# A change to a kernel

A Trainium2 kernel in raw Bass. Each change is traced through the code before it is run; then its result is given, and at the end why.

## The inputs

From the reference program:

~~~python
D_MODEL = 1024
BATCH = 1
SEQ = 512
DEPTH = 1
MIX_WIDTH = D_MODEL
MLSTM_WIDTH = D_MODEL // 2
MLSTM_HEADS = 4
MLSTM_HEAD_DIM = MLSTM_WIDTH // MLSTM_HEADS
CHUNK = 64
CONV_WIDTH = 4
POOL_WIDTH = MIX_WIDTH - MLSTM_WIDTH
POOL_WINDOWS = (2, 4, 8, 16)
POOL_GROUP = POOL_WIDTH // len(POOL_WINDOWS)
N_IN = 4 * MLSTM_WIDTH + 2 * MLSTM_HEADS + POOL_WIDTH
MEM_LEN = 256
XATTN_HEADS = 4
XATTN_HEAD_DIM = D_MODEL // XATTN_HEADS
N_EXPERTS = 16
N_GROUPS = 4
EXPERTS_PER_GROUP = N_EXPERTS // N_GROUPS
TOP_K = 2
D_EXPERT = D_MODEL // 4
MOE_BLOCK = 128
DEEPNORM_ALPHA = (2 * DEPTH) ** 0.25
DEEPNORM_BETA = (8 * DEPTH) ** -0.25
LN_EPS = 1e-5
GRID_W = 64
CTX_LEN = 256
N_MIXERS = 3
HY_ORDER = 2
HY_FILTER_WIDTH = 64
HY_EMB_DIM = 33
HY_INNER_MLPS = 2
HY_DECAY_TARGET = 1e-2
HY_SHORT_DECAY_PCT = 0.3
HY_LONG_DECAY_PCT = 1.5
RW_HEAD_DIM = 64
RW_HEADS = D_MODEL // RW_HEAD_DIM
RW_DECAY_LORA = max(32, int(round(1.8 * D_MODEL ** 0.5 / 32)) * 32)
RW_GN_EPS = 64e-5
def setup_inputs(seed=0):
    out = dict(first_inputs(seed))
    for name, value in second_inputs(seed + 1).items():
        if name != "x":
            out[name + "_2"] = value
    return out
def setup_inputs(seed=0):
    import zlib
    import numpy as np
    out = dict(_drawn_inputs(seed))
    spreads = {}
    factors = {'b_i': 64.0,
     'head_norm_g': 4.231,
     'router_bias': 2.877,
     'ln_moe_b': 2.857,
     'hy_b_in_2': 3.639,
     'hy_conv_b_2': 3.456,
     'hy_f_b1_2': 2.795,
     'hy_f_freq_2': 8.0,
     'hy_b_out_2': 3.732,
     'pool_scale': 3.311}
    for name, (base, spread) in spreads.items():
        noise = np.random.default_rng([zlib.crc32(name.encode()), seed]).standard_normal(out[name].shape)
        drawn = base * np.exp(spread * noise) if base else spread * noise
        out[name] = __import__('jax').numpy.asarray(drawn.astype(out[name].dtype))
    for name, factor in factors.items():
        out[name] = (out[name] * factor).astype(out[name].dtype)
    return out
~~~

## The kernel

This version passes the check below. Parts that the changes do not touch are left out, as marked.

~~~python
from contextlib import ExitStack
import numpy as np
import concourse.bass as bass
from concourse import mybir
P = 128
D = 1024
KD = D // P
S = 512
ST = S // P
MEM = 256
HEADS = 4
DH = 128
# ... lines 13 to 145 left out
class Count:
# ... lines 147 to 151 left out
    def inc(self, ins, by=1):
        ins.then_inc(self.sem, by)
# ... lines 154 to 165 left out
def build(nc, ins, out):
    with ExitStack() as ctx:
        def sb(name, shape):
            return ctx.enter_context(nc.sbuf_tensor(name, shape, F32))
        def sem(name):
            return ctx.enter_context(nc.semaphore(name))
        def under(name, shape):
            with nc.sbuf_tensor(name, shape, F32) as tensor:
                return tensor
        def part(name, shape):
            return ctx.enter_context(nc.sbuf_tensor(name, shape, F32R))
# ... lines 177 to 179 left out
        f_high = part("features_high_part", [P, KD, S])
        arena = under("arena", [P, 6, KD * S])
# ... lines 182 to 184 left out
        mean_w = sb("mean_w", [P, P])
# ... lines 186 to 203 left out
        place_of = ctx.enter_context(nc.sbuf_tensor("place_of", [P, 2, ST], mybir.dt.int32))
# ... lines 205 to 224 left out
        def region(r, at=0, tiles=KD, width=S):
            return arena[:, r, at:at + tiles * width].rearrange("p (k n) -> p k n", k=tiles)
# ... lines 227 to 302 left out
        moe1_w = ins["moe1"].rearrange("g (m u) p n -> (g m) u p n", u=3)
        pos = region(5)
        h2 = region(4)
        u_hy = [region(1), region(2), region(3)]
        h2_low, z_low = low_region(4), low_region(1)
# ... lines 308 to 439 left out
        s_back = [sem(f"rows_back{t}") for t in range(ST)]
        s_cmb = sem("experts_summed")
        s_spec = sem("last_spectrum_done")
        s_rowv, s_rown = sem("row_inverse_var"), sem("rows_normal")
        s_plast = sem("last_pos_added")
        s_rowe = sem("rows_emptied_by_dve")
        s_pos = sem("pos_in")
        s_px = sem("pos_added")
# ... lines 448 to 467 left out
        def _(sp):
# ... lines 469 to 471 left out
            def load(src, columns=WIDE, held=None):
# ... lines 473 to 477 left out
                if held is None:
                    sp.dma_start(dst, src).then_inc(arrived[slot_], 16)
                else:
                    sp.dma_start(dst, src, cond=held).then_inc(arrived[slot_], 16)
# ... lines 482 to 484 left out
            def modulation_in(u):
# ... lines 486 to 490 left out
                sp.dma_start(mod_in[b].rearrange("p k n -> p (k n)"), ins["stream"][BASE["mod"] + u])\
                    .then_inc(s_min[b], 16)
            half = UNIT // 2
            sp.dma_start(x[:, 0:2, :], ins["x"][:, 0:2, :]).then_inc(s_x[0], 16)
            sp.dma_start(ring[:, 0, 0:half], ins["stream"][BASE["in"]][:, 0:half]).then_inc(s_first, 16)
            sp.dma_start(x[:, 2:4, :], ins["x"][:, 2:4, :]).then_inc(s_x[1], 16)
            sp.dma_start(ring[:, 0, half:UNIT], ins["stream"][BASE["in"]][:, half:UNIT]).then_inc(arrived[0], 16)
            used.n += 1
            turn[0] += 1
            sp.dma_start(x[:, 4:8, :], ins["x"][:, 4:8, :]).then_inc(s_x[2], 16)
            small = [(vec[:], ins["vecs"]), (wgate_in, ins["wgate"]), (gbias[:], ins["gbias"]),
                     (poolw, ins["poolw"]), (pool16[:], ins["pool16"]),
                     (router[:], ins["router"]), (rbias[:], ins["rbias"].broadcast_to([P, NE])),
                     (lower[:], ins["lower"][:, 0:EPG, 0:EPG].broadcast_to([P, EPG, EPG]))]
            load(ins["stream"][BASE["in"] + 1])
            for dst, src in small:
                sp.dma_start(dst, src).then_inc(s_vec, 16)
            load(ins["stream"][BASE["in"] + 2])
            modulation_in(0)
            load(ins["stream"][BASE["in"] + 3])
            modulation_in(1)
            modulation_in(2)
            load(ins["stream"][BASE["in"] + 4])
            for half in range(2):
                at = slice(HW * half, HW * half + HW)
                sp.dma_start(fvec[at, :], ins["fvecs"]).then_inc(s_net, 16)
                sp.dma_start(fw1[:, at], ins["fw1"]).then_inc(s_net, 16)
                sp.dma_start(fw2[:, :, at], ins["fw2"]).then_inc(s_net, 16)
            sp.dma_start(zfeat, zfeat_const).then_inc(s_net, 16)
            for u in range(RING, 14):
# ... lines 521 to 523 left out
                load(ins["stream"][BASE["in"] + (IN_ORDER[u] if u < len(IN_ORDER) else u)])
# ... lines 525 to 527 left out
            sp.dma_start(mem_t, ins["mem"]).then_inc(s_mem, 16)
            for u in range(16):
                load(ins["stream"][BASE["xkv"] + u])
# ... lines 531 to 546 left out
            def filter_in():
                sp.wait_ge(s_lno, 2 * KD)
                for a in range(2):
                    sp.dma_start(arena_low[2][:, UNIT * a:UNIT * a + UNIT].bitcast(F32), tap_const[a])\
                        .then_inc(s_tapin, 16)
                for half in range(2):
                    at = slice(HW * half, HW * half + HW)
                    sp.dma_start(fw3[at, :], ins["fw3"][:, UNIT * half:UNIT * half + UNIT]).then_inc(s_tapin, 16)
                sp.dma_start(arena_low[5][:, 3584:3584 + QC].bitcast(F32), signs_const).then_inc(s_tapin, 16)
                window_in(0)
                window_in(1)
            for p in range(PAIRS + 1):
                if p == FIRST_SPILL:
                    sp.wait_ge(s_spill, 1)
                if p in (5, 9):
                    q = 2 if p == 5 else 3
                    sp.wait_ge(s_tapw, 2 * (q - 1))
                    window_in(q)
                if p < PAIRS:
                    who = [expert(p, e) for e in range(experts_of(p))]
                    for half in range(2):
                        for e in range(experts_of(p)):
                            load(moe1_w[who[e][0], half], held=who[e][1])
                if p == 1:
                    filter_in()
                if p:
                    was = [expert(p - 1, e) for e in range(experts_of(p - 1))]
                    for e in range(experts_of(p - 1)):
                        load(moe1_w[was[e][0], 2], held=was[e][1])
            sp.wait_ge(s_used, used.at())
            arrived, turn[0] = s_arrived, phase_a
            sp.wait_ge(s_back[1], 32)
            sp.dma_start(pos, ins["pos"]).then_inc(s_pos, 16)
            sp.wait_ge(s_back[ST - 1], 32)
            for u in range(12):
                load(ins["stream"][BASE["hyin"] + u])
                if u == RING + 1:
                    sp.wait_ge(s_px, ST - 1)
                    sp.wait_ge(s_plast, 1)
                    for a in range(2):
                        sp.dma_start(arena_low[5][:, UNIT * a:UNIT * a + UNIT].bitcast(F32), fold_const[a]).then_inc(s_tab, 16)
            def spectrum_in(i):
                order, q = i // QUARTERS, i % QUARTERS
                sp.dma_start(ring[:, 6 + i % 2, :].rearrange("p (r n) -> p r n", r=8),
                             ins["spectra"][2 * (q // 2) + order, :, :, QC * (q % 2):QC * (q % 2) + QC])\
                    .then_inc(s_kin[i % 2], 16)
            def hyout_in(u):
                sp.dma_start(ring[:, HYOUT_SLOT[u], :], ins["stream"][BASE["hyout"] + u]).then_inc(s_hyo[u], 16)
                used.n += 1
            sp.wait_ge(s_used, uses_through(HYIN_END - 2))
            sp.wait_ge(s_kst, 16 * CHUNKS)
            spectrum_in(0)
            sp.dma_start(ring[:, BACK_SLOT, :], back_const).then_inc(s_tab, 16)
            sp.wait_ge(s_used, uses_through(HYIN_END - 1))
            spectrum_in(1)
            hyout_in(0)
            for i in range(2, CHUNKS):
                sp.wait_ge(s_by, i - 1)
                spectrum_in(i)
            sp.wait_ge(s_if, 2 * (CHUNKS - 1))
            hyout_in(1)
            hyout_in(2)
            sp.wait_ge(s_if, 2 * CHUNKS)
            hyout_in(3)
            sp.wait_ge(s_z1, CHUNKS)
            arrived, turn[0] = s_arrived2, 0
            with sp.Fori(0, NE // 2) as i:
                used.enter(i, 24)
                for name in ("w1", "w3"):
                    for k in range(KD // 2):
                        for e in range(2):
                            if name == "w1" and 2 * k + e in freed_by:
                                sp.wait_ge(s_used, uses_through(freed_by[2 * k + e]))
                            rows_ = ins[name][2 * i + e, 2 * k:2 * k + 2].rearrange("a p n -> (a p) n")
                            load(rows_.rearrange("(p a) n -> p (a n)", a=2))
                for k in range(KD // 2 - 1):
                    for e in range(2):
                        rows_ = ins["w2"][2 * i + e, 2 * k:2 * k + 2].rearrange("a p n -> (a p) n")
                        load(rows_.rearrange("(p a) n -> p (a n)", a=4))
                last_rows = [ins["w2"][2 * i + e, KD - 2:KD].rearrange("a p n -> (a p) n")
# ... lines 627 to 636 left out
        def _(pool):
            pool.memset(ones[:], 1.0).then_inc(s_const, 1)
            pool.memset(mean_w[:], 1.0 / D).then_inc(s_const, 1)
# ... lines 640 to 685 left out
                      allow_small_or_imprecise_dtypes=True).then_inc(s_const, 1)
            def block_in(p):
                held = CAP * experts_of(p)
                pool.indirect_dma_start(x_blk[p % 2][0:held, :], None, x_rows,
                                        bass.IndirectOffsetOnAxis(ap=row_of[0:held, TURN_OF[p]:TURN_OF[p] + 1],
                                                                  axis=0))\
                    .then_inc(s_xblk[p % 2], 16)
            def fold_sum(f):
                pool.wait_ge(s_eo, 2 * f + 2)
                pool.tensor_tensor(tap_fold[:, 0], even_odd[:, :, 0:2, :], even_odd[:, :, 2:4, :], ALU.add)\
                    .then_inc(s_folds, 1)
            pool.wait_ge(s_rows, 1)
            pool.wait_ge(s_xrow, 16 * ST)
            block_in(0)
            block_in(1)
            fold_sum(0)
            for p in range(PAIRS):
                if p + 2 < PAIRS:
                    pool.wait_ge(s_used, TURN["hyin"] + first_up(p) + 1)
                    block_in(p + 2)
                for f in ending_at(p):
                    if f + 1 < CHUNKS:
                        fold_sum(f + 1)
            pool.wait_ge(s_spec, 1)
            pool.wait_ge(s_place, 1)
            for r in range(2):
                pool.wait_ge(s_yst[r], 16 * (PAIRS // 2 + r))
# ... lines 713 to 719 stand in the diff
                at = slice(P * t, P * t + P)
                if t < 2:
                    pool.wait_ge(s_ea, ROWS_BACK + 2 * t + 2)
                else:
                    pool.wait_ge(s_rowe, 2)
                pool.tensor_tensor(x[:, :, at], x[:, :, at], pos[:, :, at], ALU.add).then_inc(s_px, 1)
            for i in range(CHUNKS):
                kc, ks = by_kc[i % 2], by_ks[i % 2]
                pool.wait_ge(s_by, i + 1)
                pool.tensor_copy(kc[0:1, 0, 1, :], ks[0:1, 0, 1, :]).then_inc(s_fix, 1)
                pool.wait_ge(s_fix, 2 * i + 1)
                pool.memset(ks[0:1, 0, :, :], 0.0).then_inc(s_fix, 1)
                pool.wait_ge(s_fix, 2 * i + 2)
                pool.tensor_tensor(kc[:, :, 0, :], kc[:, :, 0, :], ks[:, :, 1, :], ALU.subtract).then_inc(s_k, 1)
                if i < CHUNKS - 1:
                    pool.tensor_tensor(ks[:, :, 0, :], ks[:, :, 0, :], kc[:, :, 1, :], ALU.add).then_inc(s_k, 1)
            pool.wait_ge(s_ea, ROOT_ROWS + 1)
            pool.wait_ge(s_aff, 1)
            for k in range(KD):
                pool.tensor_tensor(region(2)[:, k, :], region(2)[:, k, :], r_rows, ALU.mult).then_inc(s_lnm, 1)
        @block.tensor
        def _(pe):
            bk_a = Banks(psum, [0, 1, 2, 3], s_ma, s_ea)
            bk_d = Banks(psum, [4, 5, 6, 7], s_md, s_ed)
            unit_no = Count(s_used)
            turn = [0]
            owed = []
            arrived = s_arrived
# ... lines 748 to 751 left out
            def mm(o, lhs, rhs, start, stop, ends=None, tr=False):
                if tr:
                    ins_ = pe.transpose(o, lhs, rhs)
                else:
                    ins_ = pe.matmul(o, lhs, rhs, start=start, stop=stop)
                if ends is not None:
                    ends.filled.inc(ins_)
                elif owed:
                    ins_.then_inc(owed.pop(0), 1)
                return ins_
# ... lines 762 to 802 left out
            def project(units, high, low, b, n=S, fresh=0, halves=False, busy=0, then=lambda u: None,
                        ahead=lambda u, j: None):
                for u in range(units):
                    if u == 0 and fresh:
                        w = split_unit(not halves)
                        o = [begin(b), begin_next(b)]
                        keep_busy(o[0], busy)
                        for k in range(KD):
                            if halves and k == 0:
                                pe.wait_ge(s_fwlo, 1)
                            if halves and k == KD // 2:
                                pe.wait_ge(s_wlo, low_parts.n)
                            if k < fresh:
                                tiles_split[0] += 1
                                pe.wait_ge(s_flo, tiles_split[0])
                            for j in range(2):
                                at = slice(COLS * k + P * j, COLS * k + P * j + P)
                                product(o[j][:, 0:n], [w_[:, at] for w_ in w], [high[:, k, :], low[:, k, :]],
                                        k == 0, k == KD - 1, b)
                        used()
                        then(u)
                        continue
                    w = split_unit()
                    for j in range(COLS // P):
                        ahead(u, j)
                        o = begin(b)
                        for k in range(KD):
                            at = slice(COLS * k + P * j, COLS * k + P * j + P)
                            product(o[:, 0:n], [w_[:, at] for w_ in w], [high[:, k, :], low[:, k, :]],
                                    k == 0, k == KD - 1, b)
                    used()
                    then(u)
# ... lines 835 to 845 left out
            def to_tokens(src):
                for t in range(ST):
                    for half in range(2):
                        o = begin(bk_a)
                        for n in range(4):
                            mm(o[:, P * n:P * n + P], src[:, 4 * half + n, P * t:P * t + P], ident[:], True, True,
                               bk_a if n == 3 else None, tr=True)
            def keep_busy(o, n):
                for _ in range(n):
                    mm(o[:, 0:P], ones[:], mean_w[:], True, True)
# ... lines 856 to 858 left out
            def token_means(src, ready, first=0, each=0):
# ... lines 860 to 862 left out
                for k in range(KD):
# ... lines 864 to 866 left out
                    for t in range(ST):
                        mm(o[32 * t:32 * t + 32, 0:P], mean_w[:, 0:32], src[:, k, P * t:P * t + P], k == 0,
# ... lines 869 to 876 left out
            def layer_norm(src, sq, ready, means=token_means):
                means(src, ready)
# ... lines 879 to 920 left out
            project(4, f_high, x_low, bk_d, fresh=KD, halves=True, busy=12, then=after_qk)
            project_tok(2, f_high, x_low, ST, bk_a, then=after_v)
            note["u"] = bk_a.filled.n
            project(2, f_high, x_low, bk_a, then=lambda u: modulation(8 + 2 * u))
# ... lines 925 to 942 left out
            project(2, f_high, x_low, bk_a, then=after_gates)
# ... lines 944 to 993 left out
            for last in range(2):
                for n in range(4):
                    for i, k in enumerate(MIXERS):
# ... lines 997 to 1002 left out
                        product(mix_o[n], [w_[:, at:at + P] for w_ in mix_w[n // 2]],
                                [f_high[:, k, :], mixed_low[:, k, :]], i == 0, i == KD - 1, bk_m)
# ... lines 1005 to 1011 left out
            project(2, f_high, mixed_low, bk_d, then=lambda u: modulation(MOD_EARLY + 2 + 2 * u, bk_d))
# ... lines 1013 to 1026 left out
            project(4, mem_high, mem_low, bk_a, MEM, fresh=2)
# ... lines 1028 to 1030 left out
            project(4, f_high, x1_low, bk_a, fresh=KD)
# ... lines 1032 to 1058 left out
            project(4, f_high, o_x_low, bk_d, fresh=KD)
            layer_norm(region(2), region(3), summed)
            def router_logits(m, src, ready, b):
# ... lines 1062 to 1064 left out
                for k in range(KD):
                    ready(k)
                    for t in range(ST):
                        last = k == KD - 1 and t == ST - 1
                        mm(o[:, NE * t:NE * t + NE], src[:, k, P * t:P * t + P], router[:, m, k, :], False, last,
# ... lines 1070 to 1187 left out
            def sums(f):
# ... lines 1189 to 1196 left out
            def mean_of_bias():
                o = begin(bk_d)
                pe.wait_ge(s_rtab, 1)
                mm(o[:, 0:1], mean_w[:], route[:, 5, 0:1], True, True)
                mm(o[:, 0:1], mean_w[:], route[:, 5, 0:1], True, True, bk_d)
# ... lines 1202 to 1219 left out
            for p in range(1, PAIRS - 1):
# ... lines 1221 to 1228 left out
                for f in ending_at(p):
                    sums(f)
                    taps(f + 1)
                if p == 4:
                    mean_of_bias()
                if p == 6:
                    router_sums()
                    columns_paired()
            up(PAIRS - 1)
            spectrum(CHUNKS - 1, 0)
            hidden_turned(PAIRS - 1)
            down(PAIRS - 2)
            down(PAIRS - 1)
            spectrum(CHUNKS - 1, 1)
            owed.append(s_spec)
            sums(CHUNKS - 1)
            for _ in range(PADS):
                o = begin(bk_a)
                mm(o[:, 0:1], ident[:], ones[:, 0:1], True, True)
                mm(o[:, 0:1], ident[:], ones[:, 0:1], True, True, bk_a)
            assert not owed
            arrived, turn[0] = s_arrived, phase_a
            assert bk_a.filled.n == ROWS_BACK, bk_a.filled.n
            def rows_turned(t, spare):
                keep_busy(spare, 36 if t == 0 else 7)
                pe.wait_ge(s_rown, t + 1)
                for half in range(2):
                    o = begin(bk_a)
                    for j in range(4):
                        n = 4 * half + j
                        mm(o[:, P * j:P * j + P], x_tok[:, t, P * n:P * n + P], ident[:], True, True,
                           bk_a if j == 3 else None, tr=True)
            def tile_sums(o, src, t):
                for k in range(KD):
                    mm(o[32 * t:32 * t + 32, 0:P], mean_w[:, 0:32], src[:, k, P * t:P * t + P], k == 0,
                       k == KD - 1, bk_d if k == KD - 1 and t == ST - 1 else None)
            def tile_means(t):
                if t < ST - 1:
                    pe.wait_ge(s_px, t + 1)
                else:
                    pe.wait_ge(s_plast, 1)
                tile_sums(means_o, x, t)
            def tile_squares(t):
                pe.wait_ge(s_lnq, KD * ln_no[0] + 2 * t + 2)
                tile_sums(squares_o, region(2), t)
            for t in range(ST - 1):
                rows_turned(t, begin_next(bk_d))
            means_o, squares_o = begin(bk_d), begin_next(bk_d)
            tile_means(0)
            pe.wait_ge(s_ed, bk_d.filled.at(3 - len(bk_d.banks)))
            rows_turned(ST - 1, bk_d.bank(2))
            tile_means(1)
            tile_squares(0)
            tile_squares(1)
            tile_means(2)
            tile_means(ST - 1)
            tile_squares(2)
            tile_squares(ST - 1)
            ln_no[0] += 1
            pe.wait_ge(s_ed, bk_d.filled.at(-1))
            along_rows(ln_stat[:, 0, :])
            along_rows(ln_stat[:, 1, :], lambda: pe.wait_ge(s_rstd, HEADS + ln_no[0]), 6)
            note["u_hy"] = bk_a.filled.n
            bk_t = Banks(psum, [0, 1], s_tf, s_te)
            bk_i = Banks(psum, [2, 3], s_if, s_ie)
            bk_f = bk_d
            def fold_turned(i):
                pe.wait_ge(s_fold, i + 1)
                for a in range(2):
                    o = begin(bk_t)
                    for k in range(2):
                        for m in range(2):
                            mm(o[:, QC * k + P * m:QC * k + P * m + P], folded[i % 2][:, m, a, P * k:P * k + P],
                               ident[:], True, True, bk_t if k == 1 and m == 1 else None, tr=True)
            def forward(i):
                pe.wait_ge(s_te, 2 * i + 2)
                for j in range(4):
                    o = begin(bk_f)
                    odd, r = j // 2, j % 2
                    for cs in range(2):
                        part = odd ^ cs
                        for k in range(2):
                            product(o[:, QC * cs:QC * cs + QC],
                                    [f[:, 2 * cs + odd, k, P * r:P * r + P] for f in fold_table],
                                    [z[:, part, k, :] for z in z_parts(i)],
                                    k == 0, k == 1, bk_f if cs == 1 else None)
            def inverse(i):
                pe.wait_ge(s_k, 2 * i + 2)
                c, s_ = by_kc[i % 2], by_ks[i % 2]
                for m in range(2):
                    o = begin(bk_i)
                    for pq in range(2):
                        for r in range(2):
                            mm(o[:, QC * pq:QC * pq + QC], c[:, 2 * pq + r, 0, P * m:P * m + P],
                               back_table[:, pq, r, :], r == 0, False)
                        for r in range(2):
                            mm(o[:, QC * pq:QC * pq + QC], s_[:, 2 * (1 - pq) + r, 0, P * m:P * m + P],
                               back_table[:, 3 - pq, r, :], False, r == 1, bk_i if pq == 1 and r == 1 else None)
            def first_fold(u, j):
                if u == 11 and j == 1:
                    pe.wait_ge(s_ea, bk_a.filled.at(-1))
                    fold_turned(0)
            project(12, f_high, h2_low, bk_a, fresh=KD, busy=7, ahead=first_fold)
            pe.wait_ge(s_te, 2)
            fold_turned(1)
            pe.wait_ge(s_tab, 16 * 3)
            for i in range(CHUNKS):
                forward(i)
                if i == 0:
                    read(bk_a)
                elif i + 1 < CHUNKS:
                    fold_turned(i + 1)
                if i:
                    inverse(i - 1)
            inverse(CHUNKS - 1)
            note["hyout"] = bk_a.filled.n
            assert bk_a.filled.n % 4 == 0
            def inverse_emptied(u):
                if u == 0:
                    pe.wait_ge(s_ie, 2 * CHUNKS)
            project(4, f_high, z_low, bk_a, fresh=KD, then=inverse_emptied)
            token_means(region(2), lambda k: pe.wait_ge(s_res, k + 1))
            read(bk_d)
            along_rows(ln_stat[:, 0, :])
            keep_busy(begin(bk_a), 4)
            sums = [begin(bk_d), begin_next(bk_d)]
            for k in range(KD + 1):
                if k < KD:
                    pe.wait_ge(s_lnc, KD * ln_no[0] + k + 1)
                    for t in range(ST):
                        mm(sums[0][32 * t:32 * t + 32, 0:P], tab[:, 0, k, :], region(2)[:, k, P * t:P * t + P], k == 0,
                           k == KD - 1, bk_d if k == KD - 1 and t == ST - 1 else None)
                if k:
                    pe.wait_ge(s_lnq, KD * ln_no[0] + k)
                    for t in range(ST):
                        mm(sums[1][32 * t:32 * t + 32, 0:P], tab[:, 1, k - 1, :], region(5)[:, k - 1, P * t:P * t + P],
# ... lines 1365 to 1481 left out
            for k in range(KD + 1):
                for n, (src, done) in enumerate(((x, k), (region(3), k - 1))):
# ... lines 1484 to 1489 left out
                    for t in range(ST):
                        last = done == KD - 1 and t == ST - 1
                        mm(stats[n][32 * t:32 * t + 32, 0:P], mean_w[:, 0:32], src[:, done, P * t:P * t + P],
# ... lines 1493 to 1497 left out
        def _(act):
# ... lines 1499 to 1512 left out
            def split(units=1):
                for _ in range(units):
                    n = high_parts.n
                    if n < HYIN_END:
                        act.wait_ge(s_arrived[n % RING], 16 * (n // RING + 1))
                    else:
                        act.wait_ge(s_hyo[n - HYIN_END], 16)
                    if n >= HIGH:
                        act.wait_ge(s_used, uses_through(n - HIGH))
                    high_parts.inc(act.activation(w_high[n % HIGH][:], ring[:, split_slot(n), :], ACT.Copy))
            def high(dst, src, func=ACT.Copy, **more):
                act.activation(dst, src, func, **more).then_inc(s_fhi, 1)
# ... lines 1525 to 1533 left out
            def scale_out(cen, gain, shift, dst, parted=False, then=lambda k: None):
                for k in range(KD):
# ... lines 1536 to 1538 left out
                    if parted:
                        high(f_high[:, k, :], cen[:, k, :], ACT.Identity, bias=shift(k), scale=gain(k))
                    then(k)
                ln_no[0] += 1
            def rstd(dst, src):
                inv_var[0] += 1
                act.wait_ge(s_rv, inv_var[0])
                act.activation(dst, src, ACT.Sqrt).then_inc(s_rstd, 1)
# ... lines 1547 to 1561 left out
            for k in range(2):
                high(f_high[:, k, :], x[:, k, :])
# ... lines 1564 to 1567 left out
            for k in range(2, 4):
                high(f_high[:, k, :], x[:, k, :])
# ... lines 1570 to 1572 left out
            for k in range(4, KD):
                high(f_high[:, k, :], x[:, k, :])
# ... lines 1575 to 1643 left out
            for h in range(HEADS):
                if h + 1 < HEADS:
                    exps(h + 1)
                if h == 0:
                    for g in range(4):
                        act.wait_ge(s_ed, note["pool_out"] + g + 1)
                        high(f_high[:, 4 + g, :], mixed[:, 4 + g, :])
# ... lines 1651 to 1655 left out
                if h:
                    act.wait_ge(s_ho, h)
                    high(f_high[:, h - 1, :], mixed[:, h - 1, :])
            act.wait_ge(s_ho, HEADS)
            high(f_high[:, HEADS - 1, :], mixed[:, HEADS - 1, :])
# ... lines 1661 to 1706 left out
            for h in range(HEADS):
# ... lines 1708 to 1711 left out
                for n in range(2):
                    o = take()
                    high(f_high[:, 2 * h + n, :], o)
# ... lines 1715 to 1751 left out
            def spectrum_out(f, odd):
# ... lines 1753 to 1756 left out
                if odd and f + 1 < CHUNKS:
                    act.wait_ge(s_ea, bk.emptied.at())
                    q, order = f // 2, f % 2
                    act.dma_start(ins["spectra"][2 * (q // 2) + order, :, :, QC * (q % 2):QC * (q % 2) + QC],
# ... lines 1761 to 1781 left out
            for n in range(PADS):
                o = take()
                if n == PADS - 1:
                    bk.emptied.inc(act.activation(tiny[0:1, 0, 7:8], o[0:1, 0:1], ACT.Copy), PADS)
            act.activation(tiny[0:1, 0, 6:7], zero[0:1, :], ACT.Sqrt)
            def normal_rows(t):
                over, shift = row_stat(t, 14), row_stat(t, 15)
                act.wait_ge(s_rowv, t + 1)
                step.inc(act.activation(over, over, ACT.Sqrt))
                act.wait_ge(s_astep, step.at())
                step.inc(act.activation(shift, shift, ACT.Copy, scale=over))
                act.wait_ge(s_astep, step.at())
                act.activation(x_tok[:, t, :], x_tok[:, t, :], ACT.Identity, bias=shift, scale=over).then_inc(s_rown, 1)
            def rows_out(t, half):
                o = take()
                for n in range(4):
                    k = 4 * half + n
                    ins_ = act.activation(x[:, k, P * t:P * t + P], o[:, P * n:P * n + P], ACT.Identity,
                                          bias=vcol("ln_moe_b", k), scale=vcol("ln_moe_g", k))
                return ins_
            def squares_of(t):
                if t < ST - 1:
                    act.wait_ge(s_px, t + 1)
                else:
                    act.wait_ge(s_plast, 1)
                for half in range(2):
                    tiles = slice(4 * half, 4 * half + 4)
                    act.activation(region(2)[:, tiles, P * t:P * t + P], x[:, tiles, P * t:P * t + P], ACT.Square)\
                        .then_inc(s_lnq, 1)
            normal_rows(0)
            for t in range(2):
                normal_rows(t + 1)
                for half in range(2):
                    bk.emptied.inc(rows_out(t, half))
            normal_rows(ST - 1)
            squares_of(0)
            bk.filled.n += 2
            step.inc(rows_out(ST - 1, 0))
            bk.filled.n += 1
            note["last_rows"] = step.at()
            f = CHUNKS - 1
            act.dma_start(ins["spectra"][2 * (f // 4) + f % 2, :, :, QC * (f // 2 % 2):QC * (f // 2 % 2) + QC],
                          k_out.rearrange("p a j n -> p (a j) n")).then_inc(s_kst, 16)
            act.wait_ge(s_rowe, 3)
            bk.emptied.inc(act.activation(tiny[0:1, 0, 7:8], zero[0:1, :], ACT.Copy), 4)
            squares_of(1)
            split()
            squares_of(2)
            squares_of(ST - 1)
            rstd(ln_stat[:, 1, :], ln_stat[:, 1, :])
            scale_out(region(1), lambda k: modp[:, 8 + k:9 + k], lambda k: modc[:, k:k + 1], h2, True)
            act.wait_ge(s_kst, 16 * CHUNKS)
            split(2)
            def high_of_fold(i):
                for a in range(2):
                    act.wait_ge(s_tf, 2 * i + a + 1)
                    act.activation(z_parts(i)[0][:, a], psum[:, a, :].rearrange("p (k n) -> p k n", k=2), ACT.Copy)\
                        .then_inc(s_bhi, 1)
            for n in range(3 * KD):
                if n == 3 * KD - 1:
                    high_of_fold(0)
                o = take()
                if n >= 2:
                    act.wait_ge(s_uc, n - 1)
                empty(o, hy_row[:, n % 2, :], bias=vcol("hy_b_in", n))
                if n % 2 == 1 and n < 2 * 9:
                    split()
            for i in range(CHUNKS + 1):
                if i + 1 < CHUNKS:
                    high_of_fold(i + 1)
                if i:
                    order, q = (i - 1) // QUARTERS, (i - 1) % QUARTERS
                    act.wait_ge(s_fold, i)
                    for m in range(2 * q, 2 * q + 2):
                        z = u_hy[0][:, m, :]
                        act.activation(z, z, ACT.Copy, scale=z_gain[:, 8 * order + m:8 * order + m + 1]).then_inc(s_zb, 1)
                    if i == CHUNKS - 2:
# ... lines 1859 to 1862 left out
                    if order:
                        act.wait_ge(s_z1, i)
                        for m in range(2 * q, 2 * q + 2):
                            high(f_high[:, m, :], u_hy[0][:, m, :])
# ... lines 1867 to 1914 left out
        def _(dve):
# ... lines 1916 to 1951 left out
            def split(units=1):
                for _ in range(units):
                    n = low_parts.n
                    slot_ = split_slot(n)
                    dve.wait_ge(s_whi, low_parts.at(1))
                    low_parts.inc(tt(w_low[slot_][:], ring[:, slot_, :], w_high[n % HIGH][:].bitcast(F32),
                                     ALU.subtract))
# ... lines 1959 to 1964 left out
            def low(dst, src, high):
                tiles_split[0] += 1
                dve.wait_ge(s_fhi, tiles_split[0])
                tt(dst, src, high.bitcast(F32), ALU.subtract).then_inc(s_flo, 1)
            def layer_norm(src, cen, eps=LN_EPS, between=lambda: None, inside=lambda: None, low_out=None):
                done(dve.tensor_copy(ln_stat[:, 0, :], take()[:, 0:P]))
                o = take()
                for k in range(KD):
                    tt(cen[:, k, :], src[:, k, :], o, ALU.subtract).then_inc(s_lnc, 1)
# ... lines 1974 to 1990 left out
            for k in range(2):
                low(x_low[:, k, :], x[:, k, :], f_high[:, k, :])
# ... lines 1993 to 1996 left out
            for k in range(2, 4):
                low(x_low[:, k, :], x[:, k, :], f_high[:, k, :])
# ... lines 1999 to 2001 left out
            for k in range(4, KD):
                low(x_low[:, k, :], x[:, k, :], f_high[:, k, :])
# ... lines 2004 to 2136 left out
            for h in range(HEADS):
                if h + 1 < HEADS:
                    weigh(h + 1)
                if h == 0:
                    for g in range(4):
                        low(mixed_low[:, 4 + g, :], mixed[:, 4 + g, :], f_high[:, 4 + g, :])
# ... lines 2143 to 2146 left out
                if h:
                    low(mixed_low[:, h - 1, :], mixed[:, h - 1, :], f_high[:, h - 1, :])
            gated(HEADS - 1)
            low(mixed_low[:, HEADS - 1, :], mixed[:, HEADS - 1, :], f_high[:, HEADS - 1, :])
# ... lines 2151 to 2165 left out
            def low_x1(k):
# ... lines 2167 to 2170 left out
                low(x1_low[:, k, :], x[:, k, :], f_high[:, k, :])
            layer_norm(region(1), region(1), between=lambda: split(5), inside=split, low_out=low_x1)
            split(5)
            def low_o_x(h):
                for n in range(2 * h, 2 * h + 2):
                    dve.wait_ge(s_ea, note["o_x", h] + n % 2 + 1)
                    low(o_x_low[:, n, :], o_x[:, n, :], f_high[:, n, :])
# ... lines 2178 to 2316 left out
            ts(place_of[:].rearrange("p k t -> p (k t)"), own, float(PLACES - 1), ALU.min).then_inc(s_place, 1)
# ... lines 2318 to 2483 left out
            for t in range(ST):
                dve.wait_ge(s_back[t], 32)
                do(stt(x_tok[:, t, :], picked[0][:, t, :], gate_of[:, 0, t:t + 1], x_tok[:, t, :], ALU.mult, ALU.add))
                after()
                stt(x_tok[:, t, :], picked[1][:, t, :], gate_of[:, 1, t:t + 1], x_tok[:, t, :], ALU.mult, ALU.add)\
                    .then_inc(s_cmb, 1)
                dve.wait_ge(s_cmb, t + 1)
                for half in range(2):
                    do(dve.bn_stats(row_stat(t, 6 * half, 6), x_tok[:, t, 512 * half:512 * half + 512]))
                after()
                do(dve.bn_aggr(row_stat(t, 12, 2), row_stat(t, 0, 12)))
                after()
                do(ts(row_stat(t, 15), row_stat(t, 12), -1.0, ALU.mult))
                do(ts(row_stat(t, 14), row_stat(t, 13), LN_EPS, ALU.add))
                after()
                dve.reciprocal(row_stat(t, 14), row_stat(t, 14)).then_inc(s_rowv, 1)
            def rows_out(t, half):
                dve.wait_ge(s_ma, ROWS_BACK + 2 * t + half + 1)
                o = psum[:, (2 * t + half) % 4, :]
                for n in range(4):
                    k = 4 * half + n
                    ins_ = ts(x[:, k, P * t:P * t + P], o[:, P * n:P * n + P], vcol("ln_moe_g", k), ALU.mult,
                              vcol("ln_moe_b", k), ALU.add)
                ins_.then_inc(s_rowe, 1)
            assert ROWS_BACK % 4 == 0
            rows_out(2, 0)
            rows_out(2, 1)
            rows_out(ST - 1, 1)
            at = slice(P * (ST - 1), S)
            dve.wait_ge(s_pos, 16)
            dve.wait_ge(s_rowe, 3)
            dve.wait_ge(s_astep, note["last_rows"])
            tt(x[:, :, at], x[:, :, at], pos[:, :, at], ALU.add).then_inc(s_plast, 1)
            dve.wait_ge(s_px, ST - 1)
            dve.wait_ge(s_plast, 1)
            def low_h2(k):
                dve.wait_ge(s_lno, 2 * KD + k + 1)
                low(h2_low[:, k, :], h2[:, k, :], f_high[:, k, :])
            split()
            means, over, square = ln_stat[:, 0, :], ln_stat[:, 1, :], scratch[:, 0, P:2 * P]
            done(dve.tensor_copy(means, take()[:, 0:P]))
            after_bank()
            do(tt(square, means, means, ALU.mult))
            o = take()
            after()
            done(stt(over, o[:, 0:P], MOD_EPS, square, ALU.add, ALU.subtract))
            after_bank()
            dve.reciprocal(over, over).then_inc(s_rv, 1)
            inv_var[0] += 1
            centre = take()
            cen = region(1)
            for k in range(KD // 2):
                tt(cen[:, k, :], x[:, k, :], centre, ALU.subtract).then_inc(s_lnc, 1)
            spread = None
            for k in range(KD + 2):
                if k < KD:
                    if k == 0:
                        spread = take()
                    dve.wait_ge(s_lnc, KD * ln_no[0] + k + 1)
                    tt(cen[:, k, :], cen[:, k, :], spread, ALU.mult).then_inc(s_lnm, 1)
                if k + KD // 2 < KD:
                    n = k + KD // 2
                    tt(cen[:, n, :], x[:, n, :], centre, ALU.subtract).then_inc(s_lnc, 1)
                if k == KD // 2 - 1:
                    let_go(centre)
                if k == KD - 1:
                    let_go(spread)
                if k >= 2:
                    low_h2(k - 2)
            ln_no[0] += 1
            split(2)
            def fold(i):
                z = u_hy[0][:, 2 * (i % QUARTERS):2 * (i % QUARTERS) + 2, :]
                early, late = z[:, :, 0:HALF], z[:, :, :HALF - 1:-1]
                if i >= 2:
                    dve.wait_ge(s_tf, 2 * (i - 1))
                do(tt(folded[i % 2][:, :, 0, :], early, late, ALU.add))
                tt(folded[i % 2][:, :, 1, :], early, late, ALU.subtract).then_inc(s_fold, 1)
            def low_of_fold(i):
                high_, low_ = z_parts(i)
                for a in range(2):
                    dve.wait_ge(s_bhi, 2 * i + a + 1)
                    dve.tensor_tensor(low_[:, a], psum[:, a, :].rearrange("p (k n) -> p k n", k=2),
                                      high_[:, a].bitcast(F32), ALU.subtract).then_inc(s_te, 1)
            def conv_row(n):
                dst = u_hy[n // KD][:, n % KD, :]
                dve.wait_ge(s_ea, note["u_hy"] + n + 1)
                row = hy_row[:, n % 2, :]
                do(ts(dst, row, vcol("hy_conv_w", 24 + n), ALU.mult, vcol("hy_conv_b", n), ALU.add))
                after()
                do(stt(dst[:, 1:S], row[:, 0:S - 1], vcol("hy_conv_w", n), dst[:, 1:S], ALU.mult, ALU.add))
                after()
                stt(dst[:, 0:S - 1], row[:, 1:S], vcol("hy_conv_w", 48 + n), dst[:, 0:S - 1], ALU.mult, ALU.add)\
                    .then_inc(s_uc, 1)
            for n in range(3 * KD - 1):
                conv_row(n)
                if n % 2 == 1 and n < 2 * 9:
                    split()
                if n == 3 * KD - 3:
# ... lines 2583 to 2619 left out
            def low_of_z(i):
                q = i - QUARTERS
                for m in range(2 * q, 2 * q + 2):
                    low(z_low[:, m, :], u_hy[0][:, m, :], f_high[:, m, :])
# ... lines 2624 to 2735 left out
            def one_hot(first, gated):
                for t in range(ST):
                    for e in range(2):
                        place = slot[:, t, bass.ds(first + e, 1)]
                        at = slice(CAP * e, CAP * e + CAP)
                        if gated:
                            ins_ = ts(onehot_g[:, t, at], iota[:, 1:CAP + 1], place, ALU.is_equal,
                                      aff[:, t, bass.ds(first + e, 1)], ALU.mult)
# ... lines 2744 to 2792 left out
def _constants():
# ... lines 2794 to 2823 left out
    pos = np.concatenate([emb(t // 64), emb(t % 64)], -1)
    pool16 = np.stack([1.0 / np.minimum(np.arange(1, 17), w) for w in POOLW])
    lower = (np.arange(NE)[None, :] < np.arange(NE)[:, None])
    return {
        "dft": np.stack(dft), "last_row": last.reshape(ST, P, P).transpose(1, 0, 2), "zfeat": z.T,
        "window": window, "pos": pos.T.reshape(KD, P, S).transpose(1, 0, 2),
# ... lines 2830 to 2876 left out
def kernel(**inputs):
# ... lines 2878 to 2884 left out
    ins = {name[3:]: nc.dram_tensor(name, v.shape, F32, kind="ExternalInput").ap() for name, v in arrays.items()}
    ins["spectra"] = nc.dram_tensor("in_spectra", (4, P, 8, 512), F32, kind="Internal").ap()
    out = nc.dram_tensor("out", (P, KD, S), F32, kind="ExternalOutput").ap()
    build(nc, ins, out)
# ... lines 2889 to 2891 left out
~~~

## The check

Each version is built for the chip and then run in the instruction-level simulator with its race detector on. The run must end, and the outputs must be finite and agree with the reference within bounds. A version can fail by a data race, a semaphore race, a deadlock, NaN or inf, wrong values, a read of memory that it has not written, or a refusal by the build. The simulator fills memory that was never written with NaN and refuses most reads of bytes that still belong to an earlier tile. The race detector takes semaphore waits and drains, with what follows from them, as order. Queue order serves between TensorE's matmuls and transposes, except in the row-tile case below; on another engine it does not order a compute instruction's write after an earlier compute instruction's read, whatever the distance. It also counts as data races, when nothing orders them, two engines on one PSUM bank and 32-partition quadrant, reads included; two matmuls from different row tiles of one tiling mode into one bank and quadrant; and two Pool instructions in which different Q7 cores both read or both write the same 16 partitions, the cores being counted from each operand's start partition. A wait on an engine's compute instruction covers its earlier compute instructions. Most reads of SBUF or PSUM bytes last written under another tensor's name are refused, padding included.

## Change 1, to the kernel above

~~~diff
--- before.py
+++ after.py
@@ -713,7 +713,8 @@
             for t in range(ST):
                 for k in range(2):
                     pool.indirect_dma_start(picked[k][:, t, :], None, y_places,
-                                            bass.IndirectOffsetOnAxis(ap=place_of[:, k, t:t + 1], axis=0))\
+                                            bass.IndirectOffsetOnAxis(ap=place_of[:, k, t:t + 1], axis=0),
+                                            compute_op=ALU.add)\
                         .then_inc(s_back[t], 16)
             pool.wait_ge(s_pos, 16)
             for t in range(ST - 1):
~~~

### Trace

1. One hunk. In Pool's gather loop, both `pool.indirect_dma_start(picked[k][:, t, :], None, y_places, ...)` calls gain `compute_op=ALU.add`. Source `y_places` (expert output rows), index `place_of[:, k, t:t + 1]`, destinations `picked[0]` and `picked[1]` (one 1024-wide row per partition and t), and `.then_inc(s_back[t], 16)` keep their shapes. The operation on the destination becomes read, add, write instead of write.

2. Is the operand legal? Accumulation during a DMA is tied to the software descriptor generator; the Trainium skill's DMA page gives per-element accumulate to GpSimd only, and this DMA is issued from `pool`. `y_places` reaches the DVE arithmetic with no cast shown. The destination is consumed as float by `stt(...)`. Nothing printed makes the build refuse it.

3. Semaphore counts. For each t there are two DMAs, each +16, so `s_back[t]` ends at 32. DVE has `dve.wait_ge(s_back[t], 32)`, SP has `sp.wait_ge(s_back[1], 32)` and later `sp.wait_ge(s_back[ST - 1], 32)`. The sum of 32 needs both DMAs complete, as before. No count changes, so neither a hang nor a semaphore race comes from this.

4. Do two accumulating DMAs meet on the same bytes? At t=0 the destinations are `picked[0][:, 0, :]` and `picked[1][:, 0, :]`; at t=2, `[:, 2, :]` of each; at t=3, `[:, 3, :]` of each. The eight destinations are distinct by k and t. A destination row is named once per DMA, since the index selects source rows, and a repeated source is allowed. The lost-update hazard among these accumulates therefore does not arise, provided `picked[0]` and `picked[1]` are disjoint; their definition is in lines left out.

5. Does the new read of the destination race with an earlier writer? Pool first passes `pool.wait_ge(s_spec, 1)`, `pool.wait_ge(s_place, 1)` and the two `s_yst` waits. `s_spec` is owed to the first eligible matmul of `sums(CHUNKS - 1)`, so it follows `spectrum(CHUNKS - 1, 1)` on PE. A plain write already had to be ordered after previous writes and reads of those bytes, and a read needs order only after the writes. The added access asks for no order that the old write did not ask for. Later readers still wait for the full 32.

6. What does the destination hold when the add reads it? The intended sum needs zeros there. No printed `memset` or other initialisation of `picked` stands before the loop; Pool's printed memsets are `ones`, `mean_w` and the later `ks`. The `s_spec` wait suggests that the bytes served the last spectrum before: the gather is held until those matmuls are over, which fits reused storage, holding old tables or intermediates. Zeros would have had no purpose in the earlier version, where each row was overwritten.

7. Follow the value at t=0. `picked[0][:, 0, :]` becomes old0 + y0 and `picked[1][:, 0, :]` becomes old1 + y1. DVE then computes `x_tok + gate_of[:, 0] * picked[0]` and adds `gate_of[:, 1] * picked[1]`. The error is gate0·old0 + gate1·old1 for each token. At t=2 and t=3 the same happens with other stale rows. The gates do not cancel it.

8. Does normalisation hide it? `bn_stats` and `bn_aggr` run on this `x_tok`, then `normal_rows` scales and shifts it per token. An error varying over the 1024 columns is not removed by a per-token mean and variance. It enters `x`, `pos` is added, and it feeds the Hyena branch and the following output.

9. Could the read be refused instead? `arena = under("arena", ...)` and `arena_low` show storage reused under several names, and a destination last written under another name would make the accumulate's read illegal. The definition of `picked` and the last writer of those bytes are in lines left out, so this stays open as a rival.

10. Weighing: legality, counts and ordering close on printed lines. The certain fault is the addend taken from whatever `picked` held. From what is printed this is finite residue of an earlier phase, so wrong values are the forecast, with a refused read of foreign or unwritten bytes as the nearest alternative.

Verdict before the run: it gives wrong values (chance of passing: 5 in 100).

### Result

The version read memory that it had not written, or went out of bounds.

~~~text
RuntimeError: Attempt to read data for sbuf tensor arena (id: 18) accessed memory that's potentially conflicting with
  - arena_low3 (line 176, 
~~~

## Trying a fix

Step 9 named this refusal as its rival. The cut message reads `arena` (id 18) over bytes held by `arena_low3`, made at line 176, the `return` of `part`. The repair tried here clears `picked` after the existing waits, with a semaphore between each memset and the accumulating gathers.

~~~diff
--- before.py
+++ after.py
@@ -445,4 +445,5 @@
         s_rowe = sem("rows_emptied_by_dve")
         s_pos = sem("pos_in")
+        s_clear = sem("picked_cleared")
         s_px = sem("pos_added")
         s_uc = sem("hy_conv")
@@ -711,4 +712,7 @@
             for r in range(2):
                 pool.wait_ge(s_yst[r], 16 * (PAIRS // 2 + r))
+            for k in range(2):
+                pool.memset(picked[k][:, :, :], 0.0).then_inc(s_clear, 1)
+            pool.wait_ge(s_clear, 2)
             for t in range(ST):
                 for k in range(2):
~~~

Both memsets write every destination element under the name that the gathers use, and the wait for 2 orders the accumulate's read after them, so each row becomes zero plus the expert row. The memsets stand behind the same waits as the old overwriting gathers. `s_back` still reaches 32. The risks are one more semaphore against the 256 on the core, of which some are reserved, and the left-out definition of `picked`, likely two disjoint views of `arena`. Chance of passing: 86 in 100.

The patched version passed the check.

The run confirms that zeros written through `picked`, hence under the tensor that the message calls `arena`, with a wait for 2 on `s_clear`, close the refused read; a chip did not run the patched version. It cures the fault and keeps the accumulate, though the result is again the plain expert row. The first gather waits for both whole memsets, including rows of later t. The forecast's "likely two disjoint views of `arena`" guesses at left-out lines; the message bears out `arena`, but not that the two views are disjoint.

## Why change 1 failed

The check decides by its rule that most reads of SBUF or PSUM bytes last written under another tensor's name are refused, this accumulate's read of its destination among them. Before the change the gathers only overwrote their destination, so its last writer's name did not matter. A chip has no tensor names and would not refuse: by the Trainium skill's DMA page an accumulate reads its destination and writes it later, so stale data would enter each sum. That harm was not run.

The trace in hindsight. Step 9 reached the deciding question and left it "open as a rival"; step 10 then ranked wrong values first. The refusal acts at the read, before any sum reaches an output, so where the last writer used another name it comes first. Printed signs pointed there: `arena = under("arena", [P, 6, KD * S])` releases its allocation on return, which lets further tensors share the space, and `arena_low[2][:, UNIT * a:UNIT * a + UNIT]` and `arena_low[5][:, 3584:3584 + QC]` are written in `filter_in()`, early in the expert phase (`p == 1`), ahead of the gathers. The message names `arena_low3`, whose last write is in left-out lines, as is the definition of `picked`, so these signs made the refusal likely and did not settle it. The assumption that the residue was readable under the name of the destination was not tested.

Step 6 also takes the `s_spec` wait as a sign that the destination's bytes served the last spectrum. The print shows `owed.append(s_spec)` before `sums(CHUNKS - 1)`, as step 5 says, but not which bytes those matmuls use, so the link to `picked` is a guess. Steps 3 and 5 hold: two increments of 16 give 32, and the order needed is no greater than before. The patched version fits step 5, since its memsets stand behind the same waits as the old overwriting gathers and passed.

To carry over. When a DMA gains an accumulate, treat its destination as a new read: find who last wrote those bytes and under which tensor name, and where the destination is in SBUF and that name is another tensor's, expect this check to refuse the read before any wrong value appears.
